# A change to a kernel

A Trainium2 kernel in Tile for eight cores. Each change is traced through the code before it is run; then its result is given, and at the end why.

## The inputs

From the reference program:

~~~python
D_MODEL = 1024
BATCH = 1
SEQ = 1024
DEPTH = 1
CHUNK = 64
PLE_DIM = 256
HEAD_DIM = 64
SWA_HEADS = 8
SWA_KV_HEADS = 2
SWA_GROUP = SWA_HEADS // SWA_KV_HEADS
WINDOW = 128
SWA_BLOCK = WINDOW
FOX_HEADS = 8
FOX_BLOCK = 128
D_FF = 4 * D_MODEL
N_BRANCH = 2
RMS_EPS = 1e-6
SWA_Q = SWA_HEADS * HEAD_DIM
SWA_KV = SWA_KV_HEADS * HEAD_DIM
FOX_W = FOX_HEADS * HEAD_DIM
GATE_W = N_BRANCH * D_MODEL
SPLIT_POINTS = tuple(np.cumsum([SWA_Q, SWA_KV, SWA_KV, FOX_W, FOX_W, FOX_W, FOX_HEADS]).tolist())
D_IN = SPLIT_POINTS[-1] + GATE_W
N_MIXERS = 2
N_POOL_LAYERS = (DEPTH + N_MIXERS - 1) // N_MIXERS
N_GLA_LAYERS = DEPTH // N_MIXERS
POOL_WIDTH = D_MODEL
POOL_WINDOWS = (2, 4, 8, 16)
POOL_GROUPS = len(POOL_WINDOWS)
POOL_GROUP_DIM = POOL_WIDTH // POOL_GROUPS
GLA_HEADS = 4
GLA_KEY_WIDTH = D_MODEL // 2
GLA_VALUE_WIDTH = D_MODEL
GLA_HEAD_K = GLA_KEY_WIDTH // GLA_HEADS
GLA_HEAD_V = GLA_VALUE_WIDTH // GLA_HEADS
GLA_GATE_RANK = 16
GLA_GATE_NORMALIZER = 16.0
def setup_float32(seed=0):
    out = dict(first_inputs(seed))
    for name, value in second_inputs(seed + 1).items():
        if name != "x":
            out[name + "_2"] = value
    return out
def setup_float32(seed=0):
    import zlib
    import numpy as np
    out = dict(_drawn_inputs(seed))
    spreads = {}
    factors = {'g_mix': 7.282,
     'swa_sinks': 8.0,
     'g_mlp': 3.03,
     'g_ple': 8.0,
     'norm_w_2': 4.33,
     'pool_group_b_2': 5.348,
     'final_norm_w_2': 2.831}
    for name, (base, spread) in spreads.items():
        noise = np.random.default_rng([zlib.crc32(name.encode()), seed]).standard_normal(out[name].shape)
        drawn = base * np.exp(spread * noise) if base else spread * noise
        out[name] = __import__('jax').numpy.asarray(drawn.astype(out[name].dtype))
    for name, factor in factors.items():
        out[name] = (out[name] * factor).astype(out[name].dtype)
    return out
def setup_inputs():
    return {k: jnp.asarray(v).astype(jnp.bfloat16) for k, v in setup_float32(0).items()}
~~~

## The kernel

This version passes the check below. Parts that the changes do not touch are left out, as marked.

~~~python
import contextlib
import numpy as np
import ml_dtypes
import concourse.bass as bass
from concourse import mybir
from concourse.libnrt import (
    PhysicalAddress,
    get_dma_mask_from_physical,
    logical_to_physical_core_id,
)
from concourse.kernels.custom_comms.operand import DstId, remote_transfer
BF = mybir.dt.bfloat16
F32 = mybir.dt.float32
HF = mybir.dt.float16
ACT = mybir.ActivationFunctionType
ALU = mybir.AluOpType
EPS = 1e-6
# ... lines 18 to 36 left out
def _const_tables():
    i = np.arange(128)
    ident = np.eye(128, dtype=np.float32)
# ... lines 40 to 50 left out
    band = np.zeros((8, 128, 2, 4, 128), np.float32)
# ... lines 52 to 66 left out
    return shared.astype(b16), swa.astype(b16), band.reshape(8, 128, 1024).astype(b16)
def _rsqrt(nc, pool, out, var, n):
    t = pool.tile([128, 2, n], F32, name="nwt", tag=f"nwt{n}", bufs=2)
    i32 = mybir.dt.int32
    nc.vector.tensor_scalar(out=out.bitcast(i32), in0=var.bitcast(i32), scalar1=1, scalar2=None, op0=ALU.logical_shift_right)
    nc.vector.tensor_scalar(out=out.bitcast(i32), in0=out.bitcast(i32), scalar1=-1, scalar2=0x5F375A86, op0=ALU.mult, op1=ALU.add)
    for _ in range(2):
        nc.vector.tensor_tensor(out=t[:, 0], in0=out, in1=out, op=ALU.mult)
        nc.vector.scalar_tensor_tensor(out=t[:, 1], in0=t[:, 0], scalar=-0.5, in1=var, op0=ALU.mult, op1=ALU.mult)
        nc.vector.scalar_tensor_tensor(out=out, in0=t[:, 1], scalar=1.5, in1=out, op0=ALU.add, op1=ALU.mult)
SLOT = 386
# ... lines 78 to 84 stand in the diff
    nc.vector.tensor_scalar(out=t[:, 0:1].bitcast(i32), in0=t[:, 0:1].bitcast(i32), scalar1=-1, scalar2=0x5F375A86, op0=ALU.mult, op1=ALU.add)
# ... lines 86 to 92 stand in the diff
    taken, out = 0, [0] * len(targets)
    for i in order:
        dst, n = targets[i]
        free = get_dma_mask_from_physical(phys, dst) & ~taken
        pick = [e for e in (0, 1, 2, 3, 8, 9, 10, 11, 4, 5, 6, 7, 12, 13, 14, 15) if free >> e & 1][:n]
# ... lines 98 to 101 left out
def kernel(tc, ins, outs):
# ... lines 103 to 109 left out
    with contextlib.ExitStack() as top:
        wp = top.enter_context(tc.sbuf_pool(name="w", bufs=1))
        pers = top.enter_context(tc.sbuf_pool(name="pers", bufs=1))
# ... lines 113 to 115 left out
        tp = ap_
        stream = [["ps"], 0]
        banks = {"ps": 2, "pa": 3, "pt": 2, "po": 1}
        def use(*tags):
            stream[0], stream[1] = tags, 0
        def ps(shape=(128, 512), dt=F32, tag=None):
            if tag is None:
                tag = stream[0][stream[1] % len(stream[0])]
                stream[1] += 1
            return pp.tile(list(shape), dt, tag=tag, name="ps", bufs=banks[tag])
# ... lines 126 to 128 left out
        spar = pid % 2
# ... lines 130 to 135 left out
        ident, tri, cmask, identh = (cst[:, 128 * i:128 * i + 128] for i in range(4))
# ... lines 137 to 144 left out
        sc.dma_start(out=bsn[:, 0:4], in_=ins["b_forget"][:].partition_broadcast(128))
        sc.dma_start(out=bsn[:, 4:5], in_=ins["swa_sinks"][:].partition_broadcast(128))
        nc.gpsimd.dma_start(out=grow[32:36, :], in_=ins["pool_scale_2"][0].rearrange("(k p) -> k p", p=128))
        nc.gpsimd.dma_start(out=grow[36:40, :], in_=ins["pool_group_b_2"][0].rearrange("g (k p) -> (g k) p", p=128))
        nc.gpsimd.dma_start(out=grow[40:48, :], in_=ins["g_final"][:].rearrange("(k p) -> k p", p=128))
        paced = []
        def ld(out, in_, depth=3):
            i = sy.dma_start(out=out, in_=in_)
            if depth and len(paced) >= depth:
                tc.add_manual_dep(i.ins, paced[-depth].ins.name,
# ... lines 155 to 162 stand in the diff
        ld(wv[:, :, 320:324], wi[:, :, bass.ds(spar * 4 + 2304, 4)], 0)
        ld(wv[:, :, 256:320], wi[:, :, bass.ds(spar * 64 + 640, 64)], 0)
        ld(wv[:, :, 0:256], wi[:, :, bass.ds(spar * 256 + 1792, 256)], 0)
        ld(wk[:, :, 0:256], wi[:, :, bass.ds(spar * 256 + 1280, 256)], 0)
        ld(wq[:, :, 0:256], wi[:, :, bass.ds(spar * 256 + 768, 256)], 0)
        sbias = wp.tile([128, 256], BF, name="sbias")
        ld(sbias[:], swa_d[bass.ds(pid, 1), :, :].rearrange("o p f -> p (o f)"))
        wg = wp.tile([128, 2, 8, 512], BF, name="wg", tag="A16")
# ... lines 171 to 176 left out
        wpp = wp.tile([128, 2, 512], BF, name="wpp")
# ... lines 178 to 187 left out
        wf1d = ins["w_ff1"][0].rearrange("(k p) c -> p k c", p=128)
        wf1 = []
        for i in range(4):
            t = wp.tile([128, 8, 512], BF, name=f"wf1_{i}", tag=f"F8{i}")
            for hh in range(2):
                ld(t[:, 4 * hh:4 * hh + 4], wf1d[:, 4 * hh:4 * hh + 4, 512 * i:512 * i + 512])
            wf1.append(t)
        gfin = wp.tile([128, 1024], BF, name="gfin")
        ld(gfin[:], ins["final_norm_w_2"][:].unsqueeze(0).partition_broadcast(128))
        band = wp.tile([128, 2, 4, 128], BF, name="band")
# ... lines 198 to 234 stand in the diff
        R = rcv[:].bitcast(HF).rearrange("p (b w) -> p b w", b=8)
        snd2 = [ap_.tile([128, 512], BF, name=f"snd2_{c}") for c in range(2)]
        O = [pers.tile([128, 2, 4, 128], BF, name=f"O_{c}") for c in range(2)]
        buf = pers.tile([128, 2, 1024], BF, name="buf")
# ... lines 239 to 245 stand in the diff
        nc.vector.memset(onesb[:], 1.0)
        meanb = wp.tile([128, 128], BF, name="meanb")
        nc.vector.memset(meanb[:], 1.0 / 1024.0)
        coll = tc.collective(
            replica_groups=[list(range(8))],
            shared_outs=[rcv[:], O[0][:].rearrange("p a b c -> p (a b c)"), O[1][:].rearrange("p a b c -> p (a b c)"),
                         halo[0][:], halo[1][:], halo[2][:], buf[:].rearrange("p a b -> p (a b)"), gath[:].rearrange("p a b -> p (a b)")],
            sems=16)
        with coll as cc:
# ... lines 255 to 284 left out
            gT = wp.tile([128, 56], F32, name="gT")
# ... lines 286 to 291 left out
            one = wp.tile([128, 1], F32, name="one")
            nc.vector.memset(one[:], 1.0)
            def norm1(c):
                ss = tp.tile([128, 3], F32, name="ss", bufs=2)
                junk = tp.tile([128, 1024], BF, name="junk", tag="e2", bufs=6)
                nc.scalar.activation(out=junk[:], in_=xn[:, c], func=ACT.Square, accum_out=ss[:, 0:1])
                nc.vector.tensor_scalar(out=ss[:, 1:2], in0=ss[:, 0:1], scalar1=1.0 / 1024, scalar2=EPS, op0=ALU.mult, op1=ALU.add)
                _rsqrt1(nc, ss[:, 2:3], ss[:, 1:2], tp)
                xs = tp.tile([128, 1024], HF, name="xs", tag="e2", bufs=6)
                nc.vector.tensor_scalar(out=xs[:], in0=xn[:, c], scalar1=ss[:, 2:3], scalar2=None, op0=ALU.mult)
                pt = ps((128, 8, 128), HF)
                for k in range(8):
# ... lines 304 to 318 stand in the diff
                    pq = ps((128, 2, 128))
                    for b in range(2):
                        for k in range(8):
                            nc.tensor.matmul(pq[:, b], lhsT=W[:, k, off + 128 * b:off + 128 * b + 128], rhs=uT[:, c, k], start=(k == 0), stop=(k == 7))
                    dv = S[lo:lo + 64].rearrange("p (b i) w -> p b i w", i=2)
                    nc.scalar.activation(out=dv[:, :, 0, col:col + 128], in_=pq[0:64], func=ACT.Copy, scale=scale)
                    nc.vector.tensor_scalar(out=dv[:, :, 1, col:col + 128], in0=pq[64:128], scalar1=scale, scalar2=None, op0=ALU.mult)
                pk = ps()
                for k in range(8):
                    nc.tensor.matmul(pk[0:64, 0:128], lhsT=wk[:, k, 256:320], rhs=uT[:, c, k], start=(k == 0), stop=(k == 7))
                nc.vector.tensor_copy(out=S[64:128, :, 128:256], in_=pk[0:64, 0:128].unsqueeze(1).broadcast_to([64, 4, 128]))
                heads(wq, 256, 64, 0, 0.125)
                pv = ps()
                for k in range(8):
                    nc.tensor.matmul(pv[:, 0:324], lhsT=uT[:, c, k], rhs=wv[:, k], start=(k == 0), stop=(k == 7))
                forget(c, pv[:, 320:324])
                nc.scalar.copy(out=S[:, :, 256:320], in_=pv[:, 0:256].rearrange("p (j d) -> p j d", j=4))
                nc.vector.tensor_copy(out=S[:, :, 320:384], in_=pv[:, 256:320].unsqueeze(1).broadcast_to([128, 4, 64]))
                heads(wk, 0, 0, 128, 1.0)
                heads(wq, 0, 0, 0, 0.125)
                def e1(r):
                    a, s = r >> 1, r & 1
                    return [(2 * j + s, S[:, j], rcv[:, SLOT * (4 * c + a):SLOT * (4 * c + a + 1)].bitcast(HF), 4) for j in range(4)]
                send(rcv[:, SLOT * 4 * c:SLOT * 4 * (c + 1)], e1, 16, ns=E1NS)
# ... lines 343 to 349 left out
            def swa(c, po, sums, nm):
                for pr in range(2):
                    s_ = ps((128, 2, 256))
                    pb = tp.tile([128, 2, 256], HF, name="pb", bufs=3)
                    for i in range(2):
# ... lines 355 to 362 left out
                        nc.scalar.activation(out=pb[:, i, lo:256], in_=sn[:, lo:256], func=ACT.Exp, scale=-1.0, bias=n1,
                                             accum_out=sums[:, 1, 2 * pr + i:2 * pr + i + 1])
                    tps = ps((128, 2, 2, 128), HF, "pt")
# ... lines 366 to 380 left out
            def fox(c, po, sums):
                for i in range(4):
# ... lines 383 to 387 left out
                    for ch in range(nch):
# ... lines 389 to 394 left out
                        nc.vector.tensor_tensor_reduce(out=sneg[:, 512 * ch:512 * ch + w], in0=s_[:, 0:w],
                                                       in1=cb[:, 4 * ch:4 * ch + w // 128].rearrange("p a b -> p (a b)"),
                                                       scale=-1.0, scalar=(3.0e38 if ch == 0 else mm[:, 0:1]),
# ... lines 398 to 400 left out
                    tps = ps((128, 8, 128), HF, "pt")
# ... lines 402 to 410 left out
            def attention(c):
                use("pa")
                po = ps((128, 4, 128), tag="po")
# ... lines 414 to 426 left out
                for b in range(4):
                    for i in range(2):
                        nc.tensor.matmul(pc[:, b], lhsT=R[:, 4 * c + b, 384 + i:385 + i].broadcast_to([128, 128]), rhs=tri, start=(i == 0), stop=(i == 1))
                nc.vector.tensor_tensor(out=cb[:, 4 * c:4 * c + 4], in0=pc[:],
                                        in1=pre[:, 4 * c:4 * c + 4].unsqueeze(2).broadcast_to([128, 4, 128]), op=ALU.add)
                fox(c, po, sums)
                nc.vector.reciprocal(out=rs[:], in_=sums[:])
                nc.vector.tensor_tensor(out=onat[c][:].rearrange("p i (f d) -> p i f d", f=2), in0=po[:].rearrange("p i (f d) -> p i f d", f=2),
                                        in1=rs[:].rearrange("p f i -> p i f").unsqueeze(3).broadcast_to([128, 4, 2, 64]), op=ALU.mult)
                ot = ps()
# ... lines 437 to 450 stand in the diff
                    pg = ps((128, 4, 128))
                    for m in range(4):
                        for k in range(8):
                            nc.tensor.matmul(pg[:, m], lhsT=wg[:, b, k, 128 * m:128 * m + 128], rhs=uT[:, c, k], start=(k == 0), stop=(k == 7))
                    nc.scalar.activation(out=tg[:, c, b], in_=pg[:], func=ACT.Tanh, scale=0.5)
            def projection(c):
                use("ps")
                pT = tp.tile([128, 2, 128], BF, name="pT", bufs=2)
                pt = ps((128, 8, 128), BF)
# ... lines 460 to 469 stand in the diff
            def pair_gather(dst, src):
                w = src.shape[1]
                send(dst, lambda r: [(r ^ d, src, dst[:, w * (r & 1):w * (r & 1) + w], 8) for d in (1, 0)], 16, arms=128, ns=PXNS)
            def flat(t):
# ... lines 474 to 488 stand in the diff
                h[c] = pers.tile([128, 8, 128], BF, name=f"h_{c}")
                t_ = []
                for b in (1, 0):
                    py = ps((128, 4, 128))
# ... lines 493 to 505 stand in the diff
                        ch = 512 * hh + 128 * m
                        nc.tensor.matmul(pm[:, m], lhsT=xn[:, c, ch:ch + 128], rhs=identh, start=True, stop=False)
# ... lines 508 to 591 stand in the diff
                        dst = halo[1] if c == 0 else halo[2]
                    else:
# ... lines 594 to 628 stand in the diff
                    for k in range(2):
                        nc.tensor.matmul(pm[:, m], lhsT=wgr[:, g, k, 128 * (m % 2):128 * (m % 2) + 128], rhs=pls[:, 2 * g + k], start=(k == 0), stop=(k == 1))
# ... lines 631 to 675 stand in the diff
            nc.tensor.transpose(gps[:, 0:48], grow[:], ident[0:48, 0:48])
            gB = wp.tile([128, 48], BF, name="gB")
            nc.vector.tensor_copy(out=gT[:, 0:48], in_=gps[:, 0:48])
# ... lines 679 to 708 stand in the diff
~~~

## The check

Each version is built for the chip and then run in the instruction-level simulator with its race detector on. The run must end, and the outputs must be finite and agree with the reference within bounds. A version can fail by a data race, a semaphore race, a deadlock, NaN or inf, wrong values, a read of memory that it has not written, or a refusal by the build. The simulator fills memory that was never written with NaN and refuses most reads of bytes that still belong to an earlier tile. Tile gives a tile its slot at its first write; tiles of one tag take their slots in the order in which the code first writes them, while other ready work may be reordered; a deadlock over slots is found when the kernel is built. The race detector takes semaphore waits and drains, with what follows from them, as order. Queue order serves between TensorE's matmuls and transposes, except in the row-tile case below; on another engine it does not order a compute instruction's write after an earlier compute instruction's read, whatever the distance. It also counts as data races, when nothing orders them, two engines on one PSUM bank and 32-partition quadrant, reads included; two matmuls from different row tiles of one tiling mode into one bank and quadrant; and two Pool instructions in which different Q7 cores both read or both write the same 16 partitions, the cores being counted from each operand's start partition. A wait on an engine's compute instruction covers its earlier compute instructions. Most reads of SBUF or PSUM bytes last written under another tensor's name are refused, padding included.

## Change 1, to the kernel above

~~~diff
--- before.py
+++ after.py
@@ -78,7 +78,7 @@
 E1NS = 3500
 E2NS = 3500
 PXNS = 2500
-def _rsqrt1(nc, out, var, pool):
+def _rsqrt1(nc, out, var, pool, f=1.0):
     t = pool.tile([128, 3], F32, name="nw1", bufs=4)
     i32 = mybir.dt.int32
     nc.vector.tensor_scalar(out=t[:, 0:1].bitcast(i32), in0=var.bitcast(i32), scalar1=1, scalar2=None, op0=ALU.logical_shift_right)
@@ -86,7 +86,7 @@
     nc.vector.tensor_scalar(out=t[:, 1:2], in0=t[:, 0:1], scalar1=t[:, 0:1], scalar2=var, op0=ALU.mult, op1=ALU.mult)
     nc.vector.scalar_tensor_tensor(out=t[:, 0:1], in0=t[:, 1:2], scalar=3.0, in1=t[:, 0:1], op0=ALU.subtract, op1=ALU.mult)
     nc.vector.tensor_scalar(out=t[:, 1:2], in0=t[:, 0:1], scalar1=t[:, 0:1], scalar2=var, op0=ALU.mult, op1=ALU.mult)
-    nc.vector.tensor_scalar(out=t[:, 2:3], in0=t[:, 1:2], scalar1=0.0625, scalar2=-0.75, op0=ALU.mult, op1=ALU.add)
+    nc.vector.tensor_scalar(out=t[:, 2:3], in0=t[:, 1:2], scalar1=0.0625 * f, scalar2=-0.75 * f, op0=ALU.mult, op1=ALU.add)
     nc.vector.tensor_tensor(out=out, in0=t[:, 2:3], in1=t[:, 0:1], op=ALU.mult)
 def _engines(phys, targets):
     order = sorted(range(len(targets)), key=lambda i: bin(get_dma_mask_from_physical(phys, targets[i][0])).count("1"))
@@ -155,8 +155,10 @@
                                   mybir.DependencyInfo(mybir.DependencyClass.Sync, mybir.DependencyReason.DATA), reason="load pacing")
             paced.append(i)
         wi = ins["w_in"][0].rearrange("(k p) c -> p k c", p=128)
-        wq = wp.tile([128, 8, 512], BF, name="wq", tag="B8")
-        wk = wp.tile([128, 8, 320], BF, name="wk", tag="E8")
+        gath = pers.tile([128, 8, 1024], BF, name="gath")
+        gflat = gath[:].rearrange("p a b -> p (a b)")
+        wq = gflat[:, 0:4096].rearrange("p (k c) -> p k c", k=8)
+        wk = gflat[:, 4096:6656].rearrange("p (k c) -> p k c", k=8)
         wv = wp.tile([128, 8, 324], BF, name="wv")
         ld(wk[:, :, 256:320], wi[:, :, bass.ds(spar * 64 + 512, 64)], 0)
         ld(wq[:, :, 256:512], wi[:, :, bass.ds(spar * 256, 256)], 0)
@@ -198,37 +200,33 @@
         ld(band[:].rearrange("p a b c -> p (a b c)"), band_d[bass.ds(pid, 1), :, :].rearrange("o p f -> p (o f)"))
         wgr = wp.tile([128, 2, 2, 256], BF, name="wgr")
         ld(wgr[:], ins["pool_group_w_2"][0].rearrange("g (k p) c -> p g k c", p=128))
-        wpg = wpo = None
-        def load_mid():
-            nonlocal wpg, wpo
+        def load_ff2():
             wf2d = ins["w_ff2"][0].rearrange("(k p) c -> p k c", p=128)
             t0 = wp.tile([128, 8, 1024], BF, name="wf2_0", tag="A16")
             for i in range(4):
                 ld(t0[:, 2 * i:2 * i + 2], wf2d[:, 2 * i:2 * i + 2, :])
-            wpg = wp.tile([128, 8, 512], BF, name="wpg", tag="E8")
+            return [t0[:, k] for k in range(8)]
+        def load_late(wf2):
+            wf2d = ins["w_ff2"][0].rearrange("(k p) c -> p k c", p=128)
+            t = lp.tile([128, 8, 1024], BF, name="wf2_1")
+            for i in range(4):
+                ld(t[:, 2 * i:2 * i + 2], wf2d[:, 8 + 2 * i:10 + 2 * i, :])
+            wf2 += [t[:, k] for k in range(8)]
+            wpg = lp.tile([128, 8, 512], BF, name="wpg")
             for i in range(2):
                 ld(wpg[:, 4 * i:4 * i + 4], ins["w_ple_gate"][0].rearrange("(k p) c -> p k c", p=128)[:, 4 * i:4 * i + 4])
-            wpo = wp.tile([128, 4, 1024], BF, name="wpo", tag="B8")
+            wpo = lp.tile([128, 4, 1024], BF, name="wpo")
             for i in range(2):
                 ld(wpo[:, 2 * i:2 * i + 2], ins["pool_out_w_2"][0].rearrange("(k p) c -> p k c", p=128)[:, 2 * i:2 * i + 2])
-            wf2 = [t0[:, k] for k in range(8)]
-            return wf2
-        def load_ff2_tail(wf2):
-            wf2d = ins["w_ff2"][0].rearrange("(k p) c -> p k c", p=128)
-            for tag, n in (("C40", 2), ("C41", 2), ("D8", 4)):
-                k0 = len(wf2)
-                t = wp.tile([128, n, 1024], BF, name="wf2_" + tag, tag=tag)
-                for i in range(n // 2):
-                    ld(t[:, 2 * i:2 * i + 2], wf2d[:, k0 + 2 * i:k0 + 2 * i + 2, :])
-                wf2 += [t[:, k] for k in range(n)]
+            return wpg, wpo
         def load_pool():
             wpid = ins["pool_in_w_2"][0].rearrange("(k p) c -> p k c", p=128)
-            out = []
-            for b in range(2):
-                t = wp.tile([128, 8, 512], BF, name=f"wpi_{b}", tag=f"F8{b}")
-                for i in range(2):
-                    ld(t[:, 4 * i:4 * i + 4], wpid[:, 4 * i:4 * i + 4, bass.ds(spar * 512 + 1024 * b, 512)])
-                out.append(t)
+            out = [[], []]
+            for b, tag, k0, n in ((0, "D8", 0, 8), (1, "C40", 0, 4), (1, "C41", 4, 4)):
+                t = wp.tile([128, n, 512], BF, name="wpi_" + tag, tag=tag)
+                for i in range(n // 4):
+                    ld(t[:, 4 * i:4 * i + 4], wpid[:, k0 + 4 * i:k0 + 4 * i + 4, bass.ds(spar * 512 + 1024 * b, 512)])
+                out[b] += [t[:, k] for k in range(n)]
             return out
         snd1 = [ap_.tile([128, 4, SLOT], HF, name=f"snd1_{c}") for c in range(2)]
         rcv = pers.tile([128, 8 * SLOT], BF, name="rcv")
@@ -239,7 +237,6 @@
         bufA = [buf[:, 0], rcv[:, 0:1024]]
         bufB = [buf[:, 1], rcv[:, 1024:2048]]
         halo = [pers.tile([128, 512], BF, name=f"halo_{c}") for c in range(3)]
-        gath = pers.tile([128, 8, 1024], BF, name="gath")
         for c in range(2):
             nc.vector.memset(halo[c][:], 0.0)
         onesb = wp.tile([128, 128], BF, name="onesb")
@@ -304,15 +301,11 @@
                     nc.tensor.transpose(pt[:, k], xs[:, 128 * k:128 * k + 128], ident16[:])
                 nc.vector.tensor_tensor(out=uT[:, c], in0=pt[:], in1=gm[:].unsqueeze(2).broadcast_to([128, 8, 128]), op=ALU.mult)
             def forget(c, pf):
-                t = tp.tile([128, 5, 4], F32, name="fgt", bufs=2)
+                t = tp.tile([128, 2, 4], F32, name="fgt", bufs=2)
                 nc.vector.tensor_tensor(out=t[:, 0], in0=pf, in1=bs32[:, 0:4], op=ALU.add)
-                nc.scalar.activation(out=t[:, 1], in_=t[:, 0], func=ACT.Abs)
-                nc.scalar.activation(out=t[:, 2], in_=t[:, 1], func=ACT.Exp, scale=-1.0)
-                nc.scalar.activation(out=t[:, 3], in_=t[:, 2], func=ACT.Ln, bias=one[:])
-                nc.vector.tensor_scalar(out=t[:, 4], in0=t[:, 0], scalar1=-1.0, scalar2=0.0, op0=ALU.mult, op1=ALU.max)
-                nc.vector.tensor_tensor(out=t[:, 4], in0=t[:, 4], in1=t[:, 3], op=ALU.add)
-                nc.vector.tensor_copy(out=snd1[c][:, :, 384], in_=t[:, 4])
-                nc.vector.tensor_tensor(out=snd1[c][:, :, 385], in0=t[:, 4], in1=snd1[c][:, :, 384], op=ALU.subtract)
+                nc.scalar.activation(out=t[:, 1], in_=t[:, 0], func=ACT.Softplus, scale=-1.0)
+                nc.vector.tensor_copy(out=snd1[c][:, :, 384], in_=t[:, 1])
+                nc.vector.tensor_tensor(out=snd1[c][:, :, 385], in0=t[:, 1], in1=snd1[c][:, :, 384], op=ALU.subtract)
             def qkv(c):
                 S = snd1[c]
                 def heads(W, off, lo, col, scale):
@@ -437,14 +430,15 @@
                 for i in range(4):
                     nc.tensor.matmul(ot[:, 128 * i:128 * i + 128], lhsT=onat[c][:, i], rhs=identh, start=True, stop=True)
                 nc.vector.tensor_copy(out=snd2[c][:], in_=ot[:])
-                def e2(r, c=c):
+            def send2(c):
+                def e2(r):
                     a, s = r >> 1, r & 1
                     return [(t, snd2[c][64 * br:64 * br + 64, 128 * (t >> 1):128 * (t >> 1) + 128],
                              O[c][64 * s:64 * s + 64, br, a], 1)
                             for t in range(8) for br in range(2)]
                 send(O[c][:].rearrange("p a b c -> p (a b c)"), e2, 16, ns=E2NS)
             tg = pers.tile([128, 2, 2, 4, 128], BF, name="tg")
-            proj = pers.tile([128, 2, 4, 128], BF, name="proj")
+            proj = pers.tile([128, 2, 512], BF, name="proj")
             def gates(c):
                 use("ps")
                 for b in range(2):
@@ -460,10 +454,9 @@
                 for k in range(2):
                     nc.tensor.transpose(pt[:, k], pn[:, c, 128 * k:128 * k + 128], ident)
                 nc.scalar.activation(out=pT[:], in_=pt[:, 0:2], func=ACT.Copy, scale=0.5)
-                pg = ps((128, 4, 128))
-                for m in range(4):
-                    for k in range(2):
-                        nc.tensor.matmul(pg[:, m], lhsT=wpp[:, k, 128 * m:128 * m + 128], rhs=pT[:, k], start=(k == 0), stop=(k == 1))
+                pg = ps()
+                for k in range(2):
+                    nc.tensor.matmul(pg[:], lhsT=pT[:, k], rhs=wpp[:, k], start=(k == 0), stop=(k == 1))
                 nc.scalar.copy(out=proj[:, c], in_=pg[:])
             def pair_swap(dst, src):
                 send(dst, lambda r: [(r ^ 1, src, dst, 16)], 16, arms=128, ns=PXNS)
@@ -474,15 +467,11 @@
                 return t.rearrange("p a b -> p (a b)")
             def gain(i):
                 return gB[:, 8 * i:8 * i + 8].unsqueeze(2).broadcast_to([128, 8, 128])
-            def square(c):
-                sq = lp.tile([128, 8, 128], BF, name="sq", tag="ln", bufs=4)
-                nc.scalar.activation(out=sq[:], in_=h[c][:], func=ACT.Square)
+            def squares(c):
+                sq = lp.tile([128, 8, 128], BF, name="sq", bufs=2)
+                nc.scalar.activation(out=sq[:, 0:4], in_=h[c][:, 0:4], func=ACT.Square)
+                nc.vector.tensor_tensor(out=sq[:, 4:8], in0=h[c][:, 4:8], in1=h[c][:, 4:8], op=ALU.mult)
                 return sq
-            def colsum(sq, weights):
-                pm = ps()
-                for k in range(8):
-                    nc.tensor.matmul(pm[:, 0:128], lhsT=weights(k), rhs=sq[:, k], start=(k == 0), stop=(k == 7))
-                return pm
             h = [None, None]
             def mix(c):
                 use(*(("ps",), ("pa", "po"))[c])
@@ -493,13 +482,12 @@
                     for m in range(4):
                         for a in range(4):
                             nc.tensor.matmul(py[:, m], lhsT=wbr[b][:, a, 128 * m:128 * m + 128], rhs=O[c][:, b, a], start=(a == 0), stop=(a == 3))
-                    t1 = lp.tile([128, 4, 128], BF, name="t1", tag="ev", bufs=4)
+                    t1 = wp.tile([128, 4, 128], BF, name="t1", bufs=2)
                     nc.vector.scalar_tensor_tensor(out=t1[:], in0=tg[:, c, 1 - b], scalar=1.0, in1=py[:], op0=ALU.add, op1=ALU.mult)
                     t_.append(t1)
-                mixed = lp.tile([128, 4, 128], BF, name="mixed", bufs=2)
+                mixed = wp.tile([128, 4, 128], BF, name="mixed")
                 nc.vector.tensor_tensor(out=mixed[:], in0=t_[0][:], in1=t_[1][:], op=ALU.add)
-                pms = []
-                sd = lp.tile([128, 8, 128], BF, name="sd", tag="snd", bufs=3)
+                sd = wp.tile([128, 8, 128], BF, name="sd", bufs=2)
                 for hh in range(2):
                     pm = ps((128, 4, 128))
                     for m in range(4):
@@ -508,84 +496,94 @@
                         for a in range(4):
                             nc.tensor.matmul(pm[:, m], lhsT=wmx[:, a, ch:ch + 128], rhs=mixed[:, a], start=False, stop=(a == 3))
                     nc.scalar.copy(out=sd[:, 4 * hh:4 * hh + 4], in_=pm[:])
-                    pms.append(pm)
                 pair_swap(bufA[c], flat(sd[:]))
                 for hh in range(2):
-                    nc.vector.tensor_tensor(out=h[c][:, 4 * hh:4 * hh + 4], in0=pms[hh][:],
+                    nc.vector.tensor_tensor(out=h[c][:, 4 * hh:4 * hh + 4], in0=sd[:, 4 * hh:4 * hh + 4],
                                             in1=bufA[c].rearrange("p (a b) -> p a b", a=8)[:, 4 * hh:4 * hh + 4], op=ALU.add)
-            def mlp(c):
+            hid, r2 = [None, None], [None, None]
+            def mlp1(c):
                 use(*(("ps",), ("pa", "pa", "pa", "po"))[c])
-                u = lp.tile([128, 8, 128], BF, name="u", tag="ln", bufs=4)
-                nc.vector.tensor_tensor(out=u[:], in0=h[c][:], in1=gain(1), op=ALU.mult)
-                hid = lp.tile([128, 16, 128], BF, name="hid", tag="f4", bufs=2)
-                sq = square(c)
-                r2 = lp.tile([128, 128], F32, name="r2", bufs=2)
+                u = wp.tile([128, 8, 128], BF, name="u")
+                for hh in range(2):
+                    nc.vector.tensor_tensor(out=u[:, 4 * hh:4 * hh + 4], in0=h[c][:, 4 * hh:4 * hh + 4],
+                                            in1=gB[:, 8 + 4 * hh:12 + 4 * hh].unsqueeze(2).broadcast_to([128, 4, 128]), op=ALU.mult)
+                hid[c] = wp.tile([128, 16, 128], BF, name="hid")
+                sq = wp.tile([128, 8, 128], BF, name="sqm")
+                nc.scalar.activation(out=sq[:], in_=h[c][:], func=ACT.Square)
+                r2[c] = wp.tile([128, 128], F32, name="r2")
                 for q in range(4):
                     pf = ps((128, 4, 128))
                     for m in range(4):
                         for k in range(8):
                             nc.tensor.matmul(pf[:, m], lhsT=wf1[q][:, k, 128 * m:128 * m + 128], rhs=u[:, k], start=(k == 0), stop=(k == 7))
-                    hq = hid[:, 4 * q:4 * q + 4]
-                    rl = lp.tile([128, 4, 128], BF, name="rl", bufs=3)
+                    hq = hid[c][:, 4 * q:4 * q + 4]
+                    rl = wp.tile([128, 4, 128], BF, name="rl", bufs=2)
                     nc.scalar.activation(out=rl[:], in_=pf[:], func=ACT.Relu)
                     nc.vector.tensor_tensor(out=hq, in0=rl[:], in1=rl[:], op=ALU.mult)
-                    if q == 0:
-                        pm = colsum(sq, lambda k: meanb[:])
-                        nc.vector.tensor_scalar(out=r2[:], in0=pm[:, 0:128], scalar1=EPS, scalar2=None, op0=ALU.add)
-                        nc.vector.reciprocal(out=r2[:], in_=r2[:])
-                sd = lp.tile([128, 8, 128], BF, name="sd", tag="snd", bufs=3)
+                pm = ps()
+                for k in range(8):
+                    nc.tensor.matmul(pm[:, 0:128], lhsT=meanb[:], rhs=sq[:, k], start=(k == 0), stop=(k == 7))
+                nc.vector.tensor_scalar(out=r2[c][:], in0=pm[:, 0:128], scalar1=EPS, scalar2=None, op0=ALU.add)
+                nc.vector.reciprocal(out=r2[c][:], in_=r2[c][:])
+            def mlp2(c):
+                use(*(("ps",), ("pa", "pa", "pa", "po"))[c])
+                sd = wp.tile([128, 8, 128], BF, name="sd", bufs=2)
                 for hh in range(2):
                     pf = ps((128, 4, 128))
                     for m in range(4):
                         for k in range(16):
-                            nc.tensor.matmul(pf[:, m], lhsT=wf2[k][:, 512 * hh + 128 * m:512 * hh + 128 * m + 128], rhs=hid[:, k], start=(k == 0), stop=(k == 15))
-                    nc.vector.tensor_tensor(out=sd[:, 4 * hh:4 * hh + 4], in0=pf[:], in1=r2[:].unsqueeze(1).broadcast_to([128, 4, 128]), op=ALU.mult)
+                            nc.tensor.matmul(pf[:, m], lhsT=wf2[k][:, 512 * hh + 128 * m:512 * hh + 128 * m + 128], rhs=hid[c][:, k], start=(k == 0), stop=(k == 15))
+                    nc.vector.tensor_tensor(out=sd[:, 4 * hh:4 * hh + 4], in0=pf[:], in1=r2[c][:].unsqueeze(1).broadcast_to([128, 4, 128]), op=ALU.mult)
                 pair_swap(bufB[c], flat(sd[:]))
                 nc.vector.tensor_tensor(out=h[c][:], in0=h[c][:], in1=sd[:], op=ALU.add)
-                nc.vector.tensor_tensor(out=flat(h[c][:]), in0=flat(h[c][:]), in1=bufB[c], op=ALU.add)
+                for hh in range(2):
+                    nc.vector.tensor_tensor(out=h[c][:, 4 * hh:4 * hh + 4], in0=h[c][:, 4 * hh:4 * hh + 4],
+                                            in1=bufB[c].rearrange("p (a b) -> p a b", a=8)[:, 4 * hh:4 * hh + 4], op=ALU.add)
+            late = (("ps", "pt"), ("pa", "pa", "pa", "po"))
             def ple(c):
-                use(*(("ps", "pt"), ("pa", "pa", "pa", "po"))[c])
-                u = lp.tile([128, 8, 128], BF, name="u", tag="ln", bufs=4)
-                nc.vector.tensor_tensor(out=u[:], in0=h[c][:], in1=gain(2), op=ALU.mult)
-                pm = colsum(square(c), lambda k: meanb[:])
-                r_ = lp.tile([128, 128], F32, name="r2", bufs=2)
-                va = lp.tile([128, 128], F32, name="va", bufs=2)
-                nc.vector.tensor_scalar(out=va[:], in0=pm[:, 0:128], scalar1=EPS, scalar2=None, op0=ALU.add)
-                _rsqrt(nc, lp, r_[:], va[:], 128)
-                pg = ps((128, 4, 128))
-                for m in range(4):
-                    for k in range(8):
-                        nc.tensor.matmul(pg[:, m], lhsT=wpg[:, k, 128 * m:128 * m + 128], rhs=u[:, k], start=(k == 0), stop=(k == 7))
-                z = lp.tile([128, 4, 128], BF, name="z", tag="ev", bufs=4)
-                nc.vector.tensor_tensor(out=z[:], in0=pg[:], in1=r_[:].unsqueeze(1).broadcast_to([128, 4, 128]), op=ALU.mult)
-                tt = lp.tile([128, 4, 128], BF, name="tt", bufs=2)
-                nc.scalar.activation(out=tt[:], in_=z[:], func=ACT.Tanh, scale=0.5)
-                s5 = lp.tile([128, 4, 128], BF, name="s5", bufs=2)
+                use(*late[c])
+                sq = squares(c)
+                pg = ps()
+                for k in range(8):
+                    nc.tensor.matmul(pg[:], lhsT=h[c][:, k], rhs=wpg[:, k], start=(k == 0), stop=(k == 7))
+                pv = ps()
+                for k in range(8):
+                    nc.tensor.matmul(pv[:, 0:1], lhsT=sq[:, k], rhs=meanb[:, 0:1], start=(k == 0), stop=(k == 7))
+                va = lp.tile([128, 2], F32, name="va", bufs=2)
+                nc.vector.tensor_scalar(out=va[:, 0:1], in0=pv[:, 0:1], scalar1=EPS, scalar2=None, op0=ALU.add)
+                _rsqrt1(nc, va[:, 1:2], va[:, 0:1], lp, 0.5)
+                tt = lp.tile([128, 512], BF, name="tt", bufs=2)
+                nc.scalar.activation(out=tt[:], in_=pg[:], func=ACT.Tanh, scale=va[:, 1:2])
+                s5 = lp.tile([128, 512], BF, name="s5", bufs=2)
                 nc.vector.scalar_tensor_tensor(out=s5[:], in0=tt[:], scalar=1.0, in1=proj[:, c], op0=ALU.add, op1=ALU.mult)
-                pair_gather(bufA[c], flat(s5[:]))
-                nc.vector.tensor_tensor(out=flat(h[c][:]), in0=flat(h[c][:]), in1=bufA[c], op=ALU.add)
-            U, gs, xnat = [None, None], [None, None], [None, None]
-            band2 = ((0, 2), (1, 3))
+                pair_gather(bufA[c], s5[:])
+                for hh in range(2):
+                    ph = ps((128, 4, 128))
+                    for m in range(4):
+                        k = 4 * hh + m
+                        nc.tensor.matmul(ph[:, m], lhsT=ident, rhs=h[c][:, k], start=True, stop=False)
+                        nc.tensor.matmul(ph[:, m], lhsT=bufA[c][:, 128 * k:128 * k + 128], rhs=ident, start=False, stop=True)
+                    if hh == 0:
+                        nc.scalar.copy(out=h[c][:, 0:4], in_=ph[:])
+                    else:
+                        nc.vector.tensor_copy(out=h[c][:, 4:8], in_=ph[:])
+            U, gs, cols, outs_, hfs = [None, None], [None, None], [None, None], [None, None], [None, None]
             def pool_in(c):
-                use(*(("ps", "pt"), ("pa", "pa", "pa", "po"))[c])
-                u = lp.tile([128, 8, 128], BF, name="u3", tag="ln", bufs=4)
-                nc.vector.tensor_tensor(out=u[:], in0=h[c][:], in1=gT[:, 48:56].unsqueeze(2).broadcast_to([128, 8, 128]), op=ALU.mult)
-                sq = square(c)
-                pmb = colsum(sq, lambda k: meanb[:])
-                pma = colsum(sq, lambda k: g2b[:, k])
-                va = lp.tile([128, 2, 128], F32, name="va3", bufs=2)
-                nc.vector.tensor_scalar(out=va[:, 0], in0=pmb[:, 0:128], scalar1=EPS, scalar2=None, op0=ALU.add)
-                nc.vector.scalar_tensor_tensor(out=va[:, 1], in0=va[:, 0], scalar=EPS, in1=pma[:, 0:128], op0=ALU.mult, op1=ALU.add)
-                r_ = lp.tile([128, 128], F32, name="r3", bufs=2)
-                _rsqrt(nc, lp, r_[:], va[:, 1], 128)
-                rn = lp.tile([128, 3], F32, name="rn", bufs=2)
-                jk = lp.tile([128, 2, 128], BF, name="jk")
-                nc.vector.tensor_tensor_reduce(out=jk[:, 0], in0=r_[:], in1=ident, scale=1.0, scalar=0.0, op0=ALU.mult, op1=ALU.add, accum_out=rn[:, 0:1])
+                use(*late[c])
+                sq = squares(c)
                 pu = ps()
                 for k in range(8):
-                    nc.tensor.matmul(pu[:], lhsT=u[:, k], rhs=wpi[0][:, k], start=(k == 0), stop=(k == 7))
+                    nc.tensor.matmul(pu[:], lhsT=h[c][:, k], rhs=wpi[0][k], start=(k == 0), stop=(k == 7))
+                pv = ps()
+                for k in range(8):
+                    nc.tensor.matmul(pv[:, 0:2], lhsT=sq[:, k], rhs=mg2[:, k], start=(k == 0), stop=(k == 7))
+                va = lp.tile([128, 2], F32, name="va3", bufs=2)
+                nc.vector.tensor_scalar(out=va[:, 0:1], in0=pv[:, 0:1], scalar1=EPS, scalar2=None, op0=ALU.add)
+                nc.vector.scalar_tensor_tensor(out=va[:, 1:2], in0=va[:, 0:1], scalar=EPS, in1=pv[:, 1:2], op0=ALU.mult, op1=ALU.add)
+                rn = cols[c] = lp.tile([128, 4], F32, name="rn", bufs=2)
+                _rsqrt(nc, lp, rn[:, 0:2], va[:], 2)
                 U[c] = lp.tile([128, 512], BF, name=f"U_{c}")
-                nc.scalar.activation(out=U[c][:], in_=pu[:], func=ACT.Copy, scale=rn[:, 0:1])
+                nc.scalar.activation(out=U[c][:], in_=pu[:], func=ACT.Copy, scale=rn[:, 1:2])
                 def e6(r):
                     a = r >> 1
                     if a == 3:
@@ -594,35 +592,35 @@
                         dst = halo[c]
                     return [((r + 2) % 8, U[c][112:128, :], dst[112:128, :], 8)]
                 send([halo[0][:], halo[1][:]] if c == 0 else [halo[1][:], halo[2][:]], e6, 8, ns=PXNS)
-                pg = ps((128, 4, 128))
+                nc.vector.tensor_scalar(out=rn[:, 2:3], in0=rn[:, 1:2], scalar1=0.5, scalar2=None, op0=ALU.mult)
+                nc.vector.tensor_scalar(out=rn[:, 3:4], in0=rn[:, 2:3], scalar1=va[:, 0:1], scalar2=rn[:, 0:1], op0=ALU.mult, op1=ALU.mult)
+                pg = ps()
+                for k in range(8):
+                    nc.tensor.matmul(pg[:], lhsT=h[c][:, k], rhs=wpi[1][k], start=(k == 0), stop=(k == 7))
+                tt = lp.tile([128, 512], BF, name="tt", bufs=2)
+                nc.scalar.activation(out=tt[:], in_=pg[:], func=ACT.Tanh, scale=rn[:, 2:3])
+                zz = lp.tile([128, 512], BF, name="zz", bufs=2)
+                nc.vector.tensor_scalar(out=zz[:], in0=pg[:], scalar1=rn[:, 3:4], scalar2=None, op0=ALU.mult)
+                nc.vector.scalar_tensor_tensor(out=zz[:], in0=tt[:], scalar=1.0, in1=zz[:], op0=ALU.add, op1=ALU.mult)
+                pt = ps((128, 8, 128), BF)
                 for m in range(4):
-                    for k in range(8):
-                        nc.tensor.matmul(pg[:, m], lhsT=wpi[1][:, k, 128 * m:128 * m + 128], rhs=u[:, k], start=(k == 0), stop=(k == 7))
-                z = lp.tile([128, 4, 128], BF, name="z", tag="ev", bufs=4)
-                nc.vector.tensor_tensor(out=z[:], in0=pg[:], in1=r_[:].unsqueeze(1).broadcast_to([128, 4, 128]), op=ALU.mult)
-                tt = lp.tile([128, 4, 128], BF, name="tt", bufs=2)
-                nc.scalar.activation(out=tt[:], in_=z[:], func=ACT.Tanh, scale=0.5)
+                    nc.tensor.transpose(pt[:, m], zz[:, 128 * m:128 * m + 128], ident)
                 gs[c] = lp.tile([128, 4, 128], BF, name="gs", bufs=2)
                 for m in range(4):
-                    nc.vector.scalar_tensor_tensor(out=z[:, m], in0=tt[:, m], scalar=1.0, in1=z[:, m], op0=ALU.add, op1=ALU.mult)
-                    nc.vector.tensor_scalar(out=gs[c][:, m], in0=z[:, m], scalar1=scl[:, m:m + 1], scalar2=None, op0=ALU.mult)
-                nc.vector.tensor_tensor_reduce(out=jk[:, 1], in0=va[:, 0], in1=ident, scale=1.0, scalar=0.0, op0=ALU.mult, op1=ALU.add, accum_out=rn[:, 1:2])
-                _rsqrt1(nc, rn[:, 2:3], rn[:, 1:2], lp)
-                pth = [ps() for _ in range(2)]
-                for k in range(8):
-                    nc.tensor.matmul(pth[k // 4][:, 128 * (k % 4):128 * (k % 4) + 128], lhsT=h[c][:, k], rhs=diagf[:, k], start=True, stop=True)
-                xnat[c] = lp.tile([128, 1024], BF, name="xnat", bufs=2)
-                for hh in range(2):
-                    nc.scalar.activation(out=xnat[c][:, 512 * hh:512 * hh + 512], in_=pth[hh][:], func=ACT.Copy, scale=rn[:, 2:3])
-            def pool_out(c):
-                use(*(("ps", "pt"), ("pa", "pa", "pa", "po"))[c])
+                    if m % 2:
+                        nc.scalar.activation(out=gs[c][:, m], in_=pt[:, m], func=ACT.Copy, scale=gT[:, 32 + m:33 + m])
+                    else:
+                        nc.vector.tensor_scalar(out=gs[c][:, m], in0=pt[:, m], scalar1=gT[:, 32 + m:33 + m], scalar2=None, op0=ALU.mult)
+            def pool_a(c):
+                use(*late[c])
                 pl = ps((128, 4, 128))
                 for m in range(4):
                     g = m // 2
                     nc.tensor.matmul(pl[:, m], lhsT=U[c][:, 128 * m:128 * m + 128], rhs=band[:, g, c], start=True, stop=False)
                     nc.tensor.matmul(pl[:, m], lhsT=halo[c][:, 128 * m:128 * m + 128], rhs=band[:, g, 2 + c], start=False, stop=True)
                 pls = lp.tile([128, 4, 128], BF, name="pls", bufs=2)
-                nc.scalar.copy(out=pls[:], in_=pl[:])
+                nc.scalar.copy(out=pls[:, 0:2], in_=pl[:, 0:2])
+                nc.vector.tensor_copy(out=pls[:, 2:4], in_=pl[:, 2:4])
                 pm = ps((128, 4, 128))
                 for m in range(4):
                     g = m // 2
@@ -631,45 +629,59 @@
                 yy = lp.tile([128, 4, 128], BF, name="yy", bufs=2)
                 for m in range(4):
                     nc.vector.scalar_tensor_tensor(out=yy[:, m], in0=pm[:, m], scalar=gT[:, 36 + m:37 + m], in1=gs[c][:, m], op0=ALU.add, op1=ALU.mult)
+                s7 = outs_[c] = lp.tile([128, 1024], BF, name="s7", bufs=2)
                 pos = []
-                s7 = lp.tile([128, 1024], BF, name="s7", tag="snd", bufs=3)
                 for hh in range(2):
                     po = ps()
+                    for m in range(4):
+                        k = 4 * hh + m
+                        nc.tensor.matmul(po[:, 128 * m:128 * m + 128], lhsT=h[c][:, k], rhs=diagf[:, k], start=True, stop=False)
+                    pos.append(po)
+                for hh in range(2):
                     sl = slice(512 * hh, 512 * hh + 512)
-                    nc.tensor.matmul(po[:], lhsT=identh, rhs=xnat[c][:, sl], start=True, stop=False)
                     for k in range(4):
-                        nc.tensor.matmul(po[:], lhsT=yy[:, k], rhs=wpo[:, k, sl], start=False, stop=(k == 3))
-                    nc.scalar.copy(out=s7[:, sl], in_=po[:])
-                    pos.append(po)
+                        nc.tensor.matmul(pos[hh][:], lhsT=yy[:, k], rhs=wpo[:, k, sl], start=False, stop=(k == 3))
+                    if hh == 0:
+                        nc.scalar.activation(out=s7[:, sl], in_=pos[hh][:], func=ACT.Copy, scale=cols[c][:, 0:1])
+                    else:
+                        nc.vector.tensor_scalar(out=s7[:, sl], in0=pos[hh][:], scalar1=cols[c][:, 0:1], scalar2=None, op0=ALU.mult)
                 pair_swap(bufB[c], s7[:])
-                hf = lp.tile([128, 1024], F32, name="hf", tag="f4", bufs=2)
-                junk = lp.tile([128, 1024], BF, name="junk", tag="ln", bufs=4)
+            def pool_b(c):
+                s7 = outs_[c]
+                hf = lp.tile([128, 1024], BF, name="hf", bufs=2)
+                junk = lp.tile([128, 1024], BF, name="junk", bufs=1)
                 fs = lp.tile([128, 4], F32, name="fs", bufs=2)
                 for hh in range(2):
                     sl = slice(512 * hh, 512 * hh + 512)
-                    nc.vector.tensor_tensor(out=hf[:, sl], in0=pos[hh][:], in1=bufB[c][:, sl], op=ALU.add)
+                    nc.vector.tensor_tensor(out=hf[:, sl], in0=s7[:, sl], in1=bufB[c][:, sl], op=ALU.add)
                     nc.scalar.activation(out=junk[:, sl], in_=hf[:, sl], func=ACT.Square, accum_out=fs[:, hh:hh + 1])
+                hg = lp.tile([128, 1024], BF, name="hg", bufs=2)
+                for hh in range(2):
+                    sl = slice(512 * hh, 512 * hh + 512)
+                    nc.vector.tensor_tensor(out=hg[:, sl], in0=hf[:, sl], in1=gfin[:, sl], op=ALU.mult)
                 nc.vector.tensor_scalar(out=fs[:, 2:3], in0=fs[:, 0:1], scalar1=fs[:, 1:2], scalar2=1.0 / 1024, op0=ALU.add, op1=ALU.mult)
                 nc.vector.tensor_scalar(out=fs[:, 2:3], in0=fs[:, 2:3], scalar1=EPS, scalar2=None, op0=ALU.add)
                 _rsqrt1(nc, fs[:, 3:4], fs[:, 2:3], lp)
-                outb = lp.tile([128, 1024], BF, name="outb", tag="snd", bufs=3)
-                nc.vector.scalar_tensor_tensor(out=outb[:], in0=hf[:], scalar=fs[:, 3:4], in1=gfin[:], op0=ALU.mult, op1=ALU.mult)
+                outb = lp.tile([128, 1024], BF, name="outb", bufs=2)
+                nc.scalar.activation(out=outb[:, 0:512], in_=hg[:, 0:512], func=ACT.Copy, scale=fs[:, 3:4])
+                nc.vector.tensor_scalar(out=outb[:, 512:1024], in0=hg[:, 512:1024], scalar1=fs[:, 3:4], scalar2=None, op0=ALU.mult)
+                ov = outs[0][0].rearrange("(b p) d -> p b d", p=128)
                 gdst = gath[:, 4 * c:4 * c + 4].rearrange("p a b -> p (a b)")
                 sem = sems[0]
                 def e8(r):
                     a, s = r >> 1, r & 1
                     return [(0, outb[:, 512 * s:512 * s + 512], gath[:, 4 * c + a, 512 * s:512 * s + 512], 8)]
                 send(gdst, e8, None)
-                ov = outs[0][0].rearrange("(b p) d -> p b d", p=128)
                 for arm in tc.SwitchCoreId([mybir.EngineType.Pool, mybir.EngineType.SP], n=512):
                     if arm.logical % 8 == 0:
                         cc.wait_inc(sem, 64, acquire=[gdst])
                         sy.dma_start(out=ov[:, 4 * c:4 * c + 4, :], in_=gath[:, 4 * c:4 * c + 4, :])
             norm1(0)
+            qkv(0)
             norm1(1)
-            qkv(0)
             qkv(1)
             attention(0)
+            send2(0)
             gates(0)
             use("ps")
             gps = ps((128, 1024), BF)
@@ -679,30 +691,38 @@
             nc.vector.tensor_copy(out=gB[:], in_=gps[:, 0:48])
             nc.vector.tensor_tensor(out=gT[:, 48:56], in0=gT[:, 24:32], in1=gT[:, 40:48], op=ALU.mult)
             attention(1)
+            gates(1)
+            wf2 = load_ff2()
             projection(0)
-            gates(1)
             projection(1)
-            scl = wp.tile([128, 4], F32, name="scl")
-            nc.vector.tensor_scalar(out=scl[:], in0=gT[:, 32:36], scalar1=0.5, scalar2=None, op0=ALU.mult)
+            mix(0)
+            send2(1)
+            mlp1(0)
             early.close()
             lp = top.enter_context(tc.sbuf_pool(name="late", bufs=1, reuse_waits="tile"))
-            wf2 = load_mid()
-            mix(0)
+            wpg, wpo = load_late(wf2)
             mix(1)
-            load_ff2_tail(wf2)
-            mlp(0)
-            g2b = wp.tile([128, 8, 128], BF, name="g2b")
+            wpi = load_pool()
+            mlp2(0)
+            mg2 = wp.tile([128, 8, 2], BF, name="mg2")
             diagf = wp.tile([128, 8, 128], BF, name="diagf")
+            nc.vector.memset(mg2[:, :, 0], 1.0 / 1024.0)
             g2 = wp.tile([128, 8], F32, name="g2")
-            nc.vector.tensor_tensor(out=g2[:], in0=gT[:, 40:48], in1=gT[:, 40:48], op=ALU.mult)
+            nc.vector.tensor_scalar(out=g2[:], in0=gT[:, 40:48], scalar1=1.0 / 1024.0, scalar2=None, op0=ALU.mult)
+            nc.vector.tensor_tensor(out=mg2[:, :, 1], in0=g2[:], in1=gT[:, 40:48], op=ALU.mult)
             for k in range(8):
-                nc.vector.tensor_scalar(out=g2b[:, k], in0=meanb[:], scalar1=g2[:, k:k + 1], scalar2=None, op0=ALU.mult)
-                nc.vector.tensor_scalar(out=diagf[:, k], in0=ident, scalar1=gT[:, 40 + k:41 + k], scalar2=None, op0=ALU.mult)
-            mlp(1)
-            wpi = load_pool()
+                nc.vector.tensor_scalar(out=wpg[:, k], in0=wpg[:, k], scalar1=gT[:, 16 + k:17 + k], scalar2=None, op0=ALU.mult)
+            for k in range(8):
+                nc.vector.tensor_scalar(out=diagf[:, k], in0=identh, scalar1=gT[:, 40 + k:41 + k], scalar2=None, op0=ALU.mult)
+                nc.scalar.activation(out=wpi[0][k], in_=wpi[0][k], func=ACT.Copy, scale=gT[:, 48 + k:49 + k])
+                nc.vector.tensor_scalar(out=wpi[1][k], in0=wpi[1][k], scalar1=gT[:, 48 + k:49 + k], scalar2=None, op0=ALU.mult)
             ple(0)
             pool_in(0)
+            mlp1(1)
+            mlp2(1)
+            pool_a(0)
             ple(1)
+            pool_b(0)
             pool_in(1)
-            pool_out(0)
-            pool_out(1)
+            pool_a(1)
+            pool_b(1)
~~~

### Trace

1. Hunks in order.
- `_rsqrt1` gains `f`, multiplied into the last two constants.
- `gath` [128,8,1024] moves ahead of the loads. `wq` and `wk` become views of its columns 0:4096 and 4096:6656, and tags B8 and E8 go.
- `load_mid` and `load_ff2_tail` become `load_ff2` (A16) and `load_late` (three `lp` tiles). `load_pool` uses D8, C40, C41 instead of F80, F81.
- `forget` uses one `ACT.Softplus`.
- `e2` moves into `send2(c)`.
- `proj` becomes token-major.
- `mix` and `mlp1` take their tiles from `wp`. `mlp` splits in two.
- `ple`, `pool_in`, `pool_a`, `pool_b` are rewritten token-major, with gains folded into `wpg`, `wpi`, `diagf`.
- The driver is reordered: `send2(1)` and `mlp1(0)` come before `early.close()`.

2. `_rsqrt1`. With y the first iterate, `t[:,0]` is -2y after the `subtract` line, so `t[:,1]` is 4y²v. The last factor is f(0.25y²v - 0.75), and times -2y it gives f(1.5y - 0.5y³v). The default 1.0 leaves the other callers unchanged.

3. Can a peer's write into `gath` meet a local read of the weights? 8·512 = 4096 and 8·320 = 2560, so `wk` ends at 6656 of 8192, in bounds. The bytes are written and read under the name `gath`.
- Core 0 is the `e8` target. Its last weight reads feed `snd1[1]`, and `e1` sends that. `attention(1)` and then `send2(1)` follow, and the loop `for t in range(8)` reaches every core.
- A peer reads `O[1]` in `mix(1)` before it can reach `pool_b`. This gives a chain of dependences from the reads to the remote writes. The body of `send` is left out, but the printed exchanges carry the order.

4. `forget`. Softplus at scale -1 is log(1+exp(-z)), which the five removed lines computed as max(-z,0) + log(1+exp(-|z|)). The columns of `t` that are read, 0 and 1, are both written. The Trainium skill does not say whether Softplus is in a table set, so no finding rests on it.

5. Weight tags. `wpi` needs 8·512·2 = 8192 B in D8 and 4096 B in each of C40 and C41. The tiles they replace are those of `mix`, and `load_pool()` follows `mix(1)`. `wf1` keeps F80 to F83, and `mlp1(1)`, which comes after `load_pool()`, still reads it. A16 passes from `wg` to `wf2_0` after `gates(1)`. No slot cycle appears: `hid`, with one slot, is written in `mlp1(0)`, read in `mlp2(0)`, and written again in `mlp1(1)`.

6. `ple` algebra. `proj` is pT.T @ wpp, [token, 512], and the 0.5 is in `pT`. `wpg` is scaled by `gT[:, 16 + k]` before `ple(0)`, and `va[:, 1:2]` is half the reciprocal root, so the tanh argument equals the old one. In the add, `lhsT=ident, rhs=h` gives h, and `lhsT=bufA[..128k..], rhs=ident` gives the transposed block. Each 128-column region opens with `start=True` and closes before the next opens, so the bank-wide clearing of written bits harms no open group.

7. `pool_a` opens four regions of one bank: `po[:, 128*m:...]` with `start=True, stop=False` for m = 0..3, then adds a full-width `matmul(pos[hh][:], ..., start=False)`. Does the start for m = 1 spoil m = 0? The Trainium skill's PSUM page says a `first_mm` clears the bits of the whole 2 KiB bank on the quadrants written. After m = 3 only columns 384:512 have the bit set. At k = 0 the full-width product would therefore overwrite columns 0:384, where the residual `h·diagf` stands, and add only in 384:512. From k = 1 everything adds. Three quarters of each half would lose its residual on this path, with finite values. By the PSUM page this is a wrong-value fault on the chip.

8. Checking step 7 against neighbours. In `mix`, each region's residual is followed at once by its own accumulation before the next start, so it is unharmed. In `pl` of `pool_a` the pairs are also adjacent. In `pos` all four starts precede any accumulation, and the loops over `hh` are separate. PE writes land in issue order, and both loops use the same `po` tile. Could a reordering save it? The full-width k = 0 matmul must follow all four writes that it overlaps, so the clears always come first. The residual is half of h·g_final, summed over the pair, so the loss is large.

9. Space, since the late pool grew. Printed `wp` tiles:
- `wv` 5184, `sbias` 512, A16 16384, `wpp` 2048, F8x 32768, `gfin`, `band` and `wgr` 6144, `onesb` and `meanb` 512, small 388, C40, C41 and D8 16384;
- `t1` 2048, `mixed` 1024, `sd` 4096, `u` 2048, `hid` 4096, `sqm` 2048, `r2` 512, `rl` 2048, `diagf` 2048.
This is about 100,290 B. `pers`: 16384 + 6176 + 4096 + 4096 + 3072 + 4096 + 2048 + 4096 = 44,064.

10. `lp`: `wf2_1`, `wpg`, `wpo` 32768; `sq` 4096; `tt`, `s5`, `zz`, `gs`, `pls`, `yy`, `U` 14336; `s7`, `hf`, `hg`, `outb` 16384; `junk` 2048; small about 180. This is about 69,810 B. All three pools are live together: 214,160 B, plus `xn` (about 4096, still read in `mix(1)`) and the constants. The skill's SBUF page gives about 208 KiB usable, which is 212,992 B, out of 224 KiB active (229,376). The sum is above the first and below the second. How much scratch this build reserves is not printed, so a refusal is possible but not settled.

11. `pool_in`: `mg2` columns 0 and 1 are both written before use. `rn[:, 0:2]` comes from `_rsqrt` on the two variances. Column 2 is half of column 1, and column 3 is half·va·rn0, where va·rn0 approximates sqrt(va) and restores the residual scale. `_rsqrt` with n = 2 slices `t[:, 0]` as [128,2], which matches. The transposes fill regions of one bank that do not accumulate. `gs` is scaled by `gT[:, 32 + m]`, and the 0.5 is in column 3.

12. `pool_b` reads `s7` and `bufB[c]` after the swap. For c = 0 nothing between `pool_a(0)` and `pool_b(0)` rewrites `bufB[0]`: `mlp2(1)` comes earlier and uses `bufB[1]`, and `ple(1)` writes `bufA[1]`. The two `e8` exchanges each take `sems[0]` as it stands when `pool_b` is called, and the first wait now precedes `pool_in(1)`. The body of `send` that would order them is left out.

13. Weighing. The clearing of written bits in `pos` follows from printed lines on every schedule and, by the PSUM page, drops the residual in 384 of every 512 output columns. The space total would be met earlier, at the build, but depends on a reserve not shown. Ordering of the reused `gath` closes on the `e2` exchange. The forecast is a run that ends with finite outputs that disagree with the reference, and a build refusal for space is the alternative.

Verdict before the run: it gives wrong values (chance of passing: 7 in 100).

### Result

The version was refused by the build.

~~~text
ValueError: Not enough space for pool "late" with 68.4375 kb per partition, max_allocated=0 in MemoryType.SB. There was 59.9375 kb per partition left
Pool allocated at kernel.py:790
~~~

## Trying a fix

The build finds 59.9375 kb (61,376 B) per partition left for pool "late", which asks for 68.4375 kb (70,080 B). The request recounts exactly: 32,768 for `wf2_1`, `wpg`, `wpo`; 4,096 for `sq`; 14,336 for `tt` to `U`; 16,384 for `s7`, `hf`, `hg`, `outb`; 2,048 for `junk`; 448 for small tiles, padded. Step 10 left this open. The change moved weights into `load_late` and gave `w` separate mlp tiles. A repair must free 8,704 B. `hid` and `u` in `w` are idle after `mlp1(1)` and `mlp2(1)`, before `pool_b`, so `hf` with `hg`, and `junk`, can take their slots: 10,240 B. Step 7's fault remains behind the refusal: only the first residual matmul in each `po` bank may start.

~~~diff
--- before.py
+++ after.py
@@ -504,9 +504,9 @@
             def mlp1(c):
                 use(*(("ps",), ("pa", "pa", "pa", "po"))[c])
-                u = wp.tile([128, 8, 128], BF, name="u")
+                u = wp.tile([128, 8, 128], BF, name="u", tag="mu")
                 for hh in range(2):
                     nc.vector.tensor_tensor(out=u[:, 4 * hh:4 * hh + 4], in0=h[c][:, 4 * hh:4 * hh + 4],
                                             in1=gB[:, 8 + 4 * hh:12 + 4 * hh].unsqueeze(2).broadcast_to([128, 4, 128]), op=ALU.mult)
-                hid[c] = wp.tile([128, 16, 128], BF, name="hid")
+                hid[c] = wp.tile([128, 16, 128], BF, name="hid", tag="mhid")
                 sq = wp.tile([128, 8, 128], BF, name="sqm")
                 nc.scalar.activation(out=sq[:], in_=h[c][:], func=ACT.Square)
@@ -636,5 +636,5 @@
                     for m in range(4):
                         k = 4 * hh + m
-                        nc.tensor.matmul(po[:, 128 * m:128 * m + 128], lhsT=h[c][:, k], rhs=diagf[:, k], start=True, stop=False)
+                        nc.tensor.matmul(po[:, 128 * m:128 * m + 128], lhsT=h[c][:, k], rhs=diagf[:, k], start=(m == 0), stop=False)
                     pos.append(po)
                 for hh in range(2):
@@ -649,6 +649,7 @@
             def pool_b(c):
                 s7 = outs_[c]
-                hf = lp.tile([128, 1024], BF, name="hf", bufs=2)
-                junk = lp.tile([128, 1024], BF, name="junk", bufs=1)
+                hfg = wp.tile([128, 2, 1024], BF, name="hfg", tag="mhid")
+                hf, hg = hfg[:, 0], hfg[:, 1]
+                junk = wp.tile([128, 1024], BF, name="junk", tag="mu")
                 fs = lp.tile([128, 4], F32, name="fs", bufs=2)
                 for hh in range(2):
@@ -656,5 +657,4 @@
                     nc.vector.tensor_tensor(out=hf[:, sl], in0=s7[:, sl], in1=bufB[c][:, sl], op=ALU.add)
                     nc.scalar.activation(out=junk[:, sl], in_=hf[:, sl], func=ACT.Square, accum_out=fs[:, hh:hh + 1])
-                hg = lp.tile([128, 1024], BF, name="hg", bufs=2)
                 for hh in range(2):
                     sl = slice(512 * hh, 512 * hh + 512)
~~~

The late pool falls to 59,840 B against 61,376, and `w` does not grow because both shared tags keep their largest tile. Slot order is two mlp tiles, then two `pool_b` tiles, with no cycle. One start per bank leaves later residual columns clear to be overwritten, so the full-width products add everywhere. Remaining risks are `Softplus` in the simulator, the moved `e8` waits on `sems[0]`, early writes into `gath`, and rounding in the new bf16 paths. Chance of passing: 66 in 100.

The patched version passed the check.

The run confirms that the pool now fits and the outputs agree; it was not run on a chip. The patch cures the refusal, giving up the double buffering of `hf` and `hg`: those of `pool_b(1)` now wait for `pool_b(0)` to release the slot, as `junk`, which had `bufs=1`, did already. The `start=(m == 0)` line was not tested alone, so step 7's fault is not proven by a run. "Only the first residual matmul" holds for this loop order; adjacent groups, as in `mix`, may each start.

## Why change 1 failed

Pools that are live together must fit in one partition's space, and the build checks this before any run. Before the change, the `late` pool shared its slots under tags such as `snd`, `ln`, `ev` and `f4`. The second half of `w_ff2`, `wpg` and `wpo` stood in `w` slots whose earlier tiles were finished, under C40, C41, D8, E8 and B8. The repair reuses slots in the same way, so it shrinks the demand and silences no check.

On a chip. The build refuses this version, so no program exists and nothing reaches a chip.

The trace in hindsight. Steps 10 and 13 went wrong. Step 10 summed 214,160 bytes, already above the 212,992 that it quoted as usable, before adding `xn`. It then left the matter open: "How much scratch this build reserves is not printed". The Trainium skill's SBUF page gives that reserve for trn2: 16 KiB out of 224, leaving about 208 KiB. With that figure the step's own sum pointed to a refusal. Step 13 then ranked a fault of the run above one of the build, though a build refusal is met first.

Step 10 also took the small `lp` tiles as "about 180". With 32-byte slots they take 448, so `lp` is 70,080, not 69,810. The printed `wp` and `pers` sums recount correctly to within some 30 bytes.

Step 11 dropped a factor, with no bearing on the refusal: `rn[:, 3:4]` is `rn[:, 2:3]`, half of column 1, times va times column 0, not half·va·rn0.

Step 7's fault in `pos` rests on the PSUM page. No run shows it, since the failing version was never built. The patched version does not have it.

To carry over. When a change moves weights into a pool opened while others stay live and unshares its tags, add every live pool in bytes with 32-byte slots against the 208 KiB that the SBUF page gives. A sum above that forecasts a build refusal ahead of any fault of the run.
